# A change to a kernel

A Trainium2 kernel in Tile. Each change is traced through the code before it is run; then its result is given, and at the end why.

## The inputs

From the reference program:

~~~python
D_MODEL = 1024
BATCH = 1
SEQ = 1024
DEPTH = 1
D_SSM = 512
SSM_GROUP = 16
N_SSM_GROUPS = D_SSM // SSM_GROUP
SSM_STATE = 64
D_ATTN = D_MODEL - D_SSM
HEAD_DIM = 64
N_Q_HEADS = D_ATTN // HEAD_DIM
N_KV_HEADS = 2
Q_PER_KV = N_Q_HEADS // N_KV_HEADS
KV_DIM = N_KV_HEADS * HEAD_DIM
D_IN = D_SSM + D_ATTN + 2 * KV_DIM
WINDOW = 128
BLOCK = 128
N_BUCKETS = 32
MAX_DISTANCE = 128
D_FF = 2816
CONV_WIDTH = 3
N_MOD = 6
EPS = 1e-6
NEG_INF = -1e30
kernel_name = "hymba_s5_swa_sink_convffn_adaln"
~~~

The reference program's inputs, by name, type and shape:

~~~text
x: float32 [1, 1024, 1024]
c: float32 [1, 1024]
w_mod: float32 [1, 1024, 6144]
b_mod: float32 [1, 6144]
norm1_w: float32 [1, 1024]
w_in: float32 [1, 1024, 1280]
lam_re: float32 [1, 32, 64]
lam_im: float32 [1, 32, 64]
log_dt: float32 [1, 32]
ssm_b_re: float32 [1, 32, 64, 16]
ssm_b_im: float32 [1, 32, 64, 16]
ssm_c_re: float32 [1, 32, 16, 64]
ssm_c_im: float32 [1, 32, 16, 64]
ssm_d: float32 [1, 512]
w_glu: float32 [1, 512, 512]
b_glu: float32 [1, 512]
q_norm_w: float32 [1, 64]
k_norm_w: float32 [1, 64]
rel_bias: float32 [32, 8]
sinks: float32 [1, 8]
out_norm_ssm: float32 [1, 512]
out_norm_attn: float32 [1, 512]
w_out: float32 [1, 1024, 1024]
norm2_w: float32 [1, 1024]
w_up: float32 [1, 1024, 5632]
conv_w: float32 [1, 3, 5632]
conv_b: float32 [1, 5632]
w_down: float32 [1, 2816, 1024]
~~~

## The kernel

This version passes the check below. Parts that the changes do not touch are left out, as marked.

~~~python
import itertools
import math
from contextlib import ExitStack, contextmanager
import concourse.bass as bass
import concourse.tile as tile
from concourse import mybir
from concourse._compat import with_exitstack
F32 = mybir.dt.float32
F32R = mybir.dt.float32r
I32 = mybir.dt.int32
AF = mybir.ActivationFunctionType
ALU = mybir.AluOpType
ADD, SUB, MUL, MAX, MIN = ALU.add, ALU.subtract, ALU.mult, ALU.max, ALU.min
L = 1024
D = 1024
NG, NP, NH = 32, 64, 16
T = 8
NC_ = L // T
DH = 64
FFT = 22
VW = 383
SMALL = {}
# ... lines 23 to 30 left out
NSMALL = _off
PICK = {
# ... lines 33 to 35 left out
MOD_AT = (12, 14, 15, 13, 10, 12, 14, 12, 14, 10, 13, 15, 15, 15, 15, 12)
def pick(name, i):
    return PICK[name][i % len(PICK[name])]
# ... lines 39 to 41 left out
MAGIC = 12582912.0
# ... lines 43 to 47 left out
PI_LO = 3.1415925
@with_exitstack
def hymba_kernel(ctx, tc, xT, c, wmod, wu, wkvq, small, consts, relb, pq, wglu, wout, wup, wdn, out):
    nc = tc.nc
    pool = ctx.enter_context(tc.tile_pool(name="sb", bufs=1))
    pp = ctx.enter_context(tc.tile_pool(name="ps", bufs=1, space=bass.MemoryType.PSUM))
    dp = ctx.enter_context(tc.tile_pool(name="dr", bufs=1, space=bass.MemoryType.DRAM))
    bank = [pp.tile([128, 512], F32, name=f"bk{i}") for i in range(8)]
    SIZES = {"HA": 2048, "HB": 2048, "S16": 4128, "XQ": 4096}
    def new(tag, dt=F32):
        return pool.tile([128, SIZES.get(tag, 1024)], dt, tag=tag, name="t" + tag)
    class RT:
        def __init__(self, ap):
            self.r = ap
            self.f = ap.bitcast(F32)
        def __getitem__(self, key):
            return RT(self.r[key])
    def newr(tag):
        return RT(new(tag, F32R))
    vec, act, pol, sync = nc.vector, nc.scalar, nc.gpsimd, nc.sync
    class PE:
        def __init__(self):
            self.pinned, self.last = False, None
        def issue(self, f, a, k):
            if not self.pinned:
                return f(*a, **k)
            with (tc.issue_after(self.last) if self.last is not None else ExitStack()):
                i = f(*a, **k)
            self.last = i.ins
            return i
        def matmul(self, *a, **k):
            return self.issue(nc.tensor.matmul, a, k)
        def transpose(self, *a, **k):
            return self.issue(nc.tensor.transpose, a, k)
        @contextmanager
        def pin(self, on):
            was, self.pinned = self.pinned, on
            yield
            self.pinned = was
    pe = PE()
    def tt(eng, o, a, b, op):
        return eng.tensor_tensor(out=o, in0=a, in1=b, op=op)
    def ts(o, a, s1, op0, s2=None, op1=None):
        if s2 is None:
            vec.tensor_scalar(out=o, in0=a, scalar1=s1, scalar2=None, op0=op0)
        else:
            vec.tensor_scalar(out=o, in0=a, scalar1=s1, scalar2=s2, op0=op0, op1=op1)
    def stt(o, a, s, b, op0, op1):
        return vec.scalar_tensor_tensor(out=o, in0=a, scalar=s, in1=b, op0=op0, op1=op1)
    ENG = {"v": vec, "p": pol, "a": act}
    def cpy(e, o, i):
        if e == "a":
            act.copy(o, i)
        else:
            ENG[e].tensor_copy(out=o, in_=i)
    def split(x, src, hi_eng="a", lo_eng="v"):
        hi, lo = x
        cpy(hi_eng, hi.r, src)
        tt(ENG[lo_eng], lo.r, src, hi.f, SUB)
    def mm3(o, a, b, start, stop, chain=False):
        pe.matmul(o, a[0].r, b[0].r, start=start, stop=False, skip_group_check=chain)
        pe.matmul(o, a[0].r, b[1].r, start=False, stop=False, skip_group_check=chain)
        pe.matmul(o, a[1].r, b[0].r, start=False, stop=stop, skip_group_check=chain)
    def sl(x, cols):
        return x[0][:, cols], x[1][:, cols]
    def gh(ap):
        return ap.rearrange("p (g h) -> p g h", h=16)
    def half(t):
        return t[:, 0:512], t[:, 512:1024]
    sm = pool.tile([128, NSMALL], F32, name="sm")
    sync.dma_start(out=sm, in_=small)
    def S(name, j=0, n=None):
        o, w = SMALL[name]
        return sm[:, o + j:o + (w if n is None else j + n)]
    cn = pool.tile([128, 384], F32, name="cn")
    ident, ones, bdiag = cn[:, 0:128], cn[:, 128:256], cn[:, 256:384]
    early = new("S16")
    cact = new("X7")
    sync.dma_start(out=cact, in_=c.partition_broadcast(128))
    act.activation(out=cact, in_=cact, func=AF.Silu)
    cad = dp.tile([1024], F32, name="cad")
    sync.dma_start(out=cad, in_=cact[0:1, :])
    mod = pool.tile([128, 48], F32, name="mod")
    mods = pool.tile([128, 16], F32, name="mods")
    def emit_mod(j, st, ca):
        sync.dma_start(out=st, in_=wmod[j])
        vec.tensor_tensor_reduce(
            out=st, in0=st, in1=ca, scale=1.0, scalar=S("b_mod", j, 1), op0=MUL, op1=ADD,
            accum_out=mod[:, j:j + 1],
        )
    eps = S("eps")
    def rsqrt_mean(o, t_, ps, n):
        act.activation(out=o, in_=ps, func=AF.Abs_reciprocal_sqrt, scale=1.0 / n, bias=eps)
        act.activation(out=t_, in_=o, func=AF.Square, scale=math.sqrt(0.5 / n))
        stt(t_, ps, n * 1e-6, t_, ADD, MUL)
        stt(o, t_, -1.5, o, ADD, MUL)
    ab, na = [0], [3]
    def abank():
        ab[0] = (ab[0] + 1) % na[0]
        return bank[4 + ab[0]]
    sb_ = [0]
    def sbank():
        sb_[0] = (sb_[0] + 1) % 3
        return bank[5 + sb_[0]]
    mb = [0]
    def mbank():
        mb[0] = (mb[0] + 1) % 4
        return bank[mb[0]]
    evc = {}
    def evac(o, i, key):
        evc[key] = evc.get(key, -1) + 1
        cpy(pick("E" + key, evc[key]), o, i)
    def xtiles():
        xq = new("XQ")
        return [xq[:, k * 1024:(k + 1) * 1024] for k in range(4)] + [new(f"X{k}") for k in range(4, 8)]
    Bu = pool.tile([128, 32], F32, name="Bu")
    n1s = pool.tile([128, 8], F32, name="n1s")
    ts(n1s, S("n1w"), -1.0, MUL)
    hT, wus = [], []
    for k in range(8):
        if k < 2:
            t_ = newr(("HA", "HB")[k])
            hT.append((t_[:, 0:1024], t_[:, 1024:2048]))
        else:
            hT.append((newr(f"H{2 * k}"), newr(f"H{2 * k + 1}")))
    wux = newr("XQ")
    jt = new("A12")[:, 0:512]
    xs = [new("X4"), new("X5"), new("X6"), early[:, 3072:4096]]
    wst = None
    for k in range(8):
        xk = xs[k % 4]
        sync.dma_start(out=xk, in_=xT[k])
        emit_mod(8 + k, early[:, (k % 3) * 1024:(k % 3 + 1) * 1024], cact)
        if k % 2 == 0:
            wst = new(("W0", "A10")[k // 2 % 2])
            sync.dma_start(out=wst, in_=wu[k // 2])
        w = half(newr(f"U{k}") if k < 4 else wux[:, (k - 4) * 1024:(k - 3) * 1024])
        wus.append(w)
        split(w, wst[:, (k % 2) * 512:(k % 2) * 512 + 512])
        stt(mods[:, k:k + 1], mod[:, 8 + k:9 + k], 1.0, n1s[:, k:k + 1], ADD, MUL)
        hi, lo = hT[k]
        act.activation(out=hi.r, in_=xk, func=AF.Identity, scale=mods[:, k:k + 1])
        stt(lo.r, xk, mods[:, k:k + 1], hi.f, MUL, SUB)
        sq = new(("A11", "A1")[k % 2])
        act.activation(out=sq, in_=xk, func=AF.Square)
        if k == 0:
            sync.dma_start(out=cn, in_=consts[:, 0:384])
        for h in range(2):
            pe.matmul(bank[6 + h], ones, sq[:, h * 512:h * 512 + 512], start=(k == 0), stop=(k == 7))
        if k == 1:
            Q12, P12, Bs_t = new("W1"), new("U5"), new("U4")
            sync.dma_start(out=Q12, in_=pq[0])
            sync.dma_start(out=P12, in_=pq[1])
        for j in range(6):
            mm3(bank[j], sl(hT[k], slice(j, 1024, T)), w, k == 0, k == 7)
    rstd = new("X6")
    rc = pool.tile([128, 8], F32, name="rc")
    rtmp = new("A11")
    for h in range(2):
        hs = slice(h * 512, h * 512 + 512)
        rsqrt_mean(rstd[:, hs], rtmp[:, hs], bank[6 + h], D)
    for j in range(T):
        pe.matmul(bank[7][:, j:j + 1], rstd[0:1, j:1024:T], ones[0:1, 0:1], start=True, stop=True)
    act.copy(rc, bank[7][:, 0:8])
    U = new("S16")[:, 0:4096]
    Uv = U.rearrange("p (g d h) -> p g d h", d=8, h=16)
    def u_out(j, b):
        if pick("EU", j) == "a":
            act.activation(out=Uv[:, :, 7 - j, :], in_=gh(b), func=AF.Identity, scale=rc[:, j:j + 1])
        else:
            ts(Uv[:, :, 7 - j, :], gh(b), rc[:, j:j + 1], MUL)
    for j in range(6):
        u_out(j, bank[j])
    for j, b in ((6, bank[6]), (7, bank[0])):
        for k in range(8):
            mm3(b, sl(hT[k], slice(j, 1024, T)), wus[k], k == 0, k == 7)
        u_out(j, b)
    mst = [new("X4"), new("X5"), new("A9")]
    for k in range(8):
        emit_mod(k, mst[k % 3], cact)
    shs = pool.tile([128, 16], F32R, name="shs")
    shr = RT(shs.rearrange("p (k s) -> p k s", s=2))
    act.copy(shr.r[:, :, 0], mod[:, 0:8])
    tt(vec, shr.r[:, :, 1], mod[:, 0:8], shr.f[:, :, 0], SUB)
    def shift_u():
        b = mbank()
        for k in range(8):
            s_ = [shs[:, 2 * k + i:2 * k + i + 1].to_broadcast([128, 128]) for i in range(2)]
            pe.matmul(b, s_[0], wus[k][0].r, start=(k == 0), stop=False)
            pe.matmul(b, s_[0], wus[k][1].r, start=False, stop=False)
            pe.matmul(b, s_[1], wus[k][0].r, start=False, stop=(k == 7))
        tmp = new("A11")[:, 0:512]
        tt(vec, gh(tmp), gh(b), S("mod16").rearrange("p (o h) -> p o h", o=1).to_broadcast([128, 32, 16]), MUL)
        vec.tensor_reduce(out=Bu, in_=gh(tmp), axis=mybir.AxisListType.X, op=ADD)
    Q1, Q2 = Q12[:, 0:512], Q12[:, 512:1024]
    P1, P2 = P12[:, 0:512], P12[:, 512:1024]
    Bbt = pool.tile([128, 528], F32, name="Bbt")
    vec.memset(Bbt[:, 512:528], 0.0)
    Bb, Bsw, s5 = Bbt[:, 0:512], Bs_t[:, 0:512], Bs_t[:, 512:1024]
    V = [s5[:, i * 32:(i + 1) * 32] for i in range(12)]
    pwt = s5[:, 384:512]
    PWr = pool.tile([128, 288], F32, name="PWr").rearrange("p (g d) -> p g d", d=9)
    PWi = pool.tile([128, 288], F32, name="PWi").rearrange("p (g d) -> p g d", d=9)
    def dexp(o, x_, n_, r, p):
        ts(n_, x_, 1.0 / LN2, MUL, MAGIC, ADD)
        ts(n_, n_, -MAGIC, ADD)
        stt(r, n_, -LN2_HI, x_, MUL, ADD)
        stt(r, n_, -LN2_LO, r, MUL, ADD)
        ts(p, r, 1.0 / 5040.0, MUL)
        for q in (720.0, 120.0, 24.0, 6.0, 2.0, 1.0):
            stt(p, p, 1.0 / q, r, ADD, MUL)
        ts(n_, n_, 127.0, MIN, -127.0, MAX)
        ts(n_, n_, 127.0, ADD, 8388608.0, MUL)
        vec.tensor_copy(out=r.bitcast(I32), in_=n_)
        stt(o, p, 1.0, r, ADD, MUL)
    lr, dt, mag, th, sn, cs = V[0:6]
    ts(lr, S("lam_re"), -1e-4, MIN)
    li = S("lam_im")
    dexp(dt, S("log_dt"), V[6], V[7], V[8])
    tt(vec, V[9], dt, lr, MUL)
    dexp(mag, V[9], V[6], V[7], V[8])
    tt(vec, th, dt, li, MUL)
    def trig(o, quarter):
        n_, r = V[6], V[7]
        if quarter:
            ts(n_, th, 1.0 / (2 * math.pi), MUL, 0.25, ADD)
            ts(n_, n_, MAGIC, ADD)
        else:
            ts(n_, th, 1.0 / (2 * math.pi), MUL, MAGIC, ADD)
        ts(n_, n_, -MAGIC, ADD)
        stt(r, n_, -TP1, th, MUL, ADD)
        if quarter:
            ts(r, r, HP1, ADD)
        stt(r, n_, -TP2, r, MUL, ADD)
        if quarter:
            ts(r, r, HP2, ADD)
        stt(r, n_, -TP3, r, MUL, ADD)
        ts(r, r, PI_LO, MIN, -PI_LO, MAX)
        act.activation(out=o, in_=r, func=AF.Sin)
# ... lines 287 to 297 left out
    vec.reciprocal(out=den, in_=den)
    ts(am1, ar, -1.0, ADD)
    tt(vec, t0, am1, lr, MUL)
    tt(vec, t1, ai, li, MUL)
    tt(vec, fr, t0, t1, ADD)
    tt(vec, fr, fr, den, MUL)
    tt(vec, t0, ai, lr, MUL)
    tt(vec, t1, am1, li, MUL)
    tt(vec, fi, t0, t1, SUB)
    tt(vec, fi, fi, den, MUL)
    def cpow(dst, n, src, by):
        o = pwt[:, 0:32 * n].rearrange("p (g d) -> p g d", d=n)
        xr, xi = PWr[:, :, src:src + n], PWi[:, :, src:src + n]
        yr = PWr[:, :, by:by + 1].to_broadcast([128, 32, n])
        yi = PWi[:, :, by:by + 1].to_broadcast([128, 32, n])
        dr, di = PWr[:, :, dst:dst + n], PWi[:, :, dst:dst + n]
        tt(vec, dr, xr, yr, MUL)
        tt(vec, o, xi, yi, MUL)
        tt(vec, dr, dr, o, SUB)
        tt(vec, di, xr, yi, MUL)
        tt(vec, o, xi, yr, MUL)
        tt(vec, di, di, o, ADD)
    cpow(2, 1, 1, 1)
    cpow(3, 2, 1, 2)
    cpow(5, 4, 1, 4)
    def bg(v):
        return v.rearrange("p (g o) -> p g o", o=1).to_broadcast([128, 32, 16])
    f2, t2 = V[0], V[1]
    ts(t0, fi, S("nsgn"), MUL)
    ts(f2, fr, S("nsgn"), MUL)
    ts(t2, fi, -1.0, MUL)
    tt(vec, gh(Bb), gh(Q1), bg(fr), MUL)
    tt(vec, gh(jt), gh(Q2), bg(t0), MUL)
    tt(vec, Bb, Bb, jt, ADD)
    tt(vec, gh(Bsw), gh(Q2), bg(f2), MUL)
    tt(vec, gh(jt), gh(Q1), bg(t2), MUL)
    tt(vec, Bsw, Bsw, jt, ADD)
    act.activation(out=P1, in_=P1, func=AF.Identity, scale=S("sgn"))
    act.activation(out=P2, in_=P2, func=AF.Identity, scale=S("neg"))
    def outer(eng, o, tmp, g0, ng, nd, u, v):
        o = o.rearrange("p (g d h) -> p g d h", d=nd, h=16)
        tmp = tmp.rearrange("p (g d h) -> p g d h", d=nd, h=16)
        shp = [128, ng, nd, 16]
        def bx(w_):
            return gh(w_)[:, g0:g0 + ng, :].rearrange("p g (o h) -> p g o h", o=1).to_broadcast(shp)
        def by(w_):
            return w_[:, g0:g0 + ng, 0:nd].rearrange("p g (d o) -> p g d o", o=1).to_broadcast(shp)
        tt(eng, o, bx(u), by(PWr), MUL)
        tt(eng, tmp, bx(v), by(PWi), MUL)
        tt(eng, o, o, tmp, ADD)
    IB = [new(f"A{5 + i}") for i in range(4)]
    hp = ctx.enter_context(ExitStack())
    hp.enter_context(tc.high_priority(0))
    for i in range(4):
        tmp = new("A10") if i == 3 else IB[i + 1]
        outer(vec, IB[i], tmp, 8 * i, 8, 8, Bb, Bsw)
    hp.close()
    CAt = [new(f"A{i}") for i in range(5)]
    for i in range(4):
        outer(vec, CAt[i][:, 0:1008], CAt[i + 1][:, 0:1008], 7 * i, 7, 9, P1, P2)
    for q in range(2):
        outer(vec, CAt[4][:, q * 288:(q + 1) * 288], CAt[4][:, 600:888], 28 + 2 * q, 2, 9, P1, P2)
    def CA(g):
        return CAt[g // 7][:, (g % 7) * 144:(g % 7 + 1) * 144]
    sA, sB = new("X4"), new("X5")
    scr = [(sA[:, 0:512], sB[:, 0:512]), (sA[:, 512:1024], sB[:, 512:1024])]
    kq = pool.tile([128, 1], F32, name="kq")
    stt(kq, S("qw"), 0.125, S("kw"), MUL, MUL)
    kk = newr("XQ")
    KH, KL = [kk[:, 0:1024], kk[:, 1024:2048]], [kk[:, 2048:3072], kk[:, 3072:4096]]
    vtok = new("A11")
    qx = new("X7")
    qn = []
    bcol = pool.tile([128, 6], F32, name="bcol")
    brow = pool.tile([2, 128 * 2], F32, name="brow")
    def head_w(t):
        wst = new("W0")
        sync.dma_start(out=wst, in_=wkvq[t])
        w = (newr(f"U{2 * (t % 2)}"), newr(f"U{2 * (t % 2) + 1}"))
        split(w, wst)
        if t >= 2:
            qn.append(new(("W1", "U4", "U5")[t - 2]) if t < 5 else qx)
        b, b2, r = abank(), abank(), brow[:, (t % 2) * 128:(t % 2 + 1) * 128]
        for k in range(8):
            ks = slice(k * 128, k * 128 + 128)
            pe.matmul(b[0:2, 0:128], shs[:, 2 * k:2 * k + 2], w[0].r[:, ks], start=(k == 0), stop=False)
            pe.matmul(b[0:2, 0:128], shs[:, 2 * k:2 * k + 2], w[1].r[:, ks], start=False, stop=(k == 7))
        vec.tensor_copy(out=r, in_=b[0:2, 0:128])
        with pe.pin(False):
            pe.matmul(b2[:, 0:1], r, ones[0:2, 0:1], start=True, stop=True)
        vec.tensor_copy(out=bcol[:, t:t + 1], in_=b2[:, 0:1])
        return w
    def head_mm(b, w, k, hs):
        mm3(b, sl(w, slice(k * 128, k * 128 + 128)), sl(hT[k], hs), k == 0, k == 7)
    def head_out(t, h, b):
        hs = slice(h * 512, h * 512 + 512)
        dst = (qx if t < 2 else qn[t - 2])[:, hs]
        bc = bcol[:, t:t + 1]
        tt(vec, dst, b, rstd[:, hs], MUL)
        if t == 1:
            act.activation(out=dst, in_=dst, func=AF.Identity, bias=bc)
            b2 = abank()
            for q in range(4):
                pe.transpose(b2[:, q * 128:(q + 1) * 128], dst[:, q * 128:(q + 1) * 128], ident)
            evac(vtok[:, hs], b2, "V")
            return
        sq, rs = scr[h]
        act.activation(out=sq, in_=dst, func=AF.Square, bias=bc)
        b2 = abank()
        pe.matmul(b2, bdiag, sq, start=True, stop=True)
        rsqrt_mean(rs, sq, b2, DH)
        stt(dst, dst, bc, rs, ADD, MUL)
        if t == 0:
            ts(dst, dst, kq, MUL)
            for kv in range(2):
                p0, p1 = slice(kv * 64, kv * 64 + 64), slice(64 - kv * 64, 128 - kv * 64)
                kh, kl = KH[kv][:, hs], KL[kv][:, hs]
                act.copy(kh.r[p0, :], dst[p0, :])
                act.copy(kh.r[p1, :], dst[p0, :])
                tt(vec, kl.r[p0, :], dst[p0, :], kh.f[p0, :], SUB)
                vec.tensor_copy(out=kl.r[p1, :], in_=kl.f[p0, :])
    halves = [slice(0, 512), slice(512, 1024)]
    def head(t):
        w = head_w(t)
        yield
        for h in range(2):
            b = mbank()
            for k in range(8):
                head_mm(b, w, k, halves[h])
                if k == 7:
                    with pe.pin(False):
                        head_out(t, h, b)
                yield
    pst = ExitStack()
    pst.enter_context(pe.pin(True))
    shift_u()
    h0 = itertools.chain(*[head(t) for t in range(4)])
    next(h0)
    WJt = [new(f"A{9 + i}") for i in range(4)]
    def emit_wj(i):
        b = abank()
        for q in range(4):
            g = 4 * i + q
            pe.transpose(b[:, q * 128:(q + 1) * 128], IB[g // 8][:, (g % 8) * 128:(g % 8 + 1) * 128], ident)
        evac(WJt[i // 2][:, (i % 2) * 512:(i % 2 + 1) * 512], b, "W")
    UTt = [None] * 4
    def emit_ut(i):
        if i % 2 == 0:
            UTt[i // 2] = new(f"A{5 + i // 2}")
        b = abank()
        for q in range(4):
            g = 4 * i + q
            pe.transpose(b[:, q * 128:(q + 1) * 128], U[:, g * 128:(g + 1) * 128], ident)
        for q in range(4):
            g = 4 * i + q
            act.activation(out=UTt[i // 2][:, (g % 8) * 128:(g % 8 + 1) * 128], in_=b[:, q * 128:(q + 1) * 128], func=AF.Identity, bias=Bu[:, g:g + 1])
    for i0, n_ in ((0, 4), (4, 2), (6, 2)):
        for i in range(i0, i0 + n_):
            emit_wj(i)
        for i in range(i0, i0 + n_):
            emit_ut(i)
    def UT(g):
        return UTt[g // 8][:, (g % 8) * 128:(g % 8 + 1) * 128]
    def WJ(g):
        return WJt[g // 8][:, (g % 8) * 128:(g % 8 + 1) * 128]
    scan = new("S16")
    SR = scan[:, 0:2064].rearrange("p (g c) -> p g c", c=129)
    SI = scan[:, 2064:4128].rearrange("p (g c) -> p g c", c=129)
    for i in range(4):
        br_, bi_ = abank(), abank()
        for q in range(4):
            for par in range(2):
                g = 2 * (4 * i + q) + par
                ps = slice(par * 64, par * 64 + 64)
                pe.matmul(br_[ps, q * 128:(q + 1) * 128], WJ(g)[:, 0:64], UT(g), start=True, stop=True)
                pe.matmul(bi_[ps, q * 128:(q + 1) * 128], WJ(g)[:, 64:128], UT(g), start=True, stop=True)
        next(h0)
        evac(SR[:, 4 * i:4 * i + 4, 1:129], br_.rearrange("p (g c) -> p g c", c=128), "I")
        if i != 1:
            next(h0)
        evac(SI[:, 4 * i:4 * i + 4, 1:129], bi_.rearrange("p (g c) -> p g c", c=128), "I")
    vec.memset(SR[:, :, 0:1], 0.0)
    vec.memset(SI[:, :, 0:1], 0.0)
    pst.close()
    em, mid = new("A9"), new("A10")
    rb = em[0:32, 128:136]
    mask = em[:, 256:384]
    vd = dp.tile([8, 128 * VW], F32, name="vd")
    vdv = vd.rearrange("h (p v) -> p h v", v=VW)
    sync.dma_start(out=em[0:32, 0:128], in_=consts[0:32, 384:512])
    sync.dma_start(out=rb, in_=relb)
    pol.memset(mask, -1e30)
    kd = dp.tile([16, 32, 240], F32, name="kd")
    kz = em[0:16, 512:624]
    pol.memset(kz, 0.0)
    sync.dma_start(out=kd[:, :, 0:112], in_=kz.rearrange("p (o x) -> p o x", o=1).to_broadcast([16, 32, 112]))
    rbk = [abank(), abank()]
    for h in range(8):
        pe.matmul(rbk[h // 4][:, (h % 4) * 128:(h % 4 + 1) * 128], rb[:, h:h + 1].to_broadcast([32, 128]),
                  em[0:32, 0:128], start=True, stop=True)
    for j in range(2):
        act.copy(mid[:, j * 512:(j + 1) * 512], rbk[j])
    mk = mask.rearrange("p (o v) -> p o v", o=1)
    sync.dma_start(out=vdv[:, :, 0:128], in_=mk.to_broadcast([128, 8, 128]))
    sync.dma_start(out=vdv[:, :, 256:VW], in_=mk[:, :, 0:127].to_broadcast([128, 8, 127]))
    sync.dma_start(out=vdv[:, :, 128:256], in_=mid.rearrange("p (h v) -> p h v", h=8))
    ka = new("A12")
    kav = ka.rearrange("p (i d h) -> p i d h", d=8, h=16)
    for i2 in range(2):
        b = abank()
        for i1 in range(4):
            for q in range(4):
                g = 8 * q + 4 * i2 + i1
                pe.matmul(b[32 * q:32 * q + 32, i1 * 128:(i1 + 1) * 128], Bbt[:, g * 16:g * 16 + 32], CA(g)[:, 0:128],
                          start=True, stop=True, tile_position=(0, 32 * q))
        evac(ka[:, i2 * 512:(i2 + 1) * 512], b, "K")
    ddv = pool.tile([128, 128], F32, name="ddt").rearrange("p (i h) -> p i h", h=16)
    tt(vec, ddv, S("dskip").rearrange("p (i o) -> p i o", o=1).to_broadcast([128, 8, 16]),
       S("eye16").rearrange("p (o h) -> p o h", o=1).to_broadcast([128, 8, 16]), MUL)
    tt(vec, kav[:, :, 0, :], kav[:, :, 0, :], ddv, ADD)
    for q in range(4):
        sync.dma_start(out=kd[:, 8 * q:8 * q + 8, 112:240],
                       in_=ka[32 * q:32 * q + 16, :].rearrange("p (g x) -> p g x", x=128))
    Tb = [new("A9").rearrange("p (h j) -> p h j", h=4), new("A10").rearrange("p (h j) -> p h j", h=4)]
    for kv in range(2):
        flat = vd[4 * kv:4 * kv + 4, 127:127 + 128 * (VW - 1)]
        sync.dma_start(out=Tb[kv], in_=flat.rearrange("h (p v) -> p h v", v=VW - 1)[:, :, 0:256])
    with pe.pin(True):
        for _ in range(17):
            next(h0, None)
    for _ in h0:
        pass
    last = [(t, w, h, mbank()) for t, w in [(t, head_w(t)) for t in (4, 5)] for h in range(2)]
# ... lines 531 to 535 left out
    ep = pool.tile([128, 14 * 16], F32, name="ep")
# ... lines 537 to 541 left out
        vec.tensor_copy(out=er[0][ps, :], in_=PWr[ps, par:32:2, 8])
        vec.tensor_copy(out=ei[0][ps, :], in_=PWi[ps, par:32:2, 8])
# ... lines 544 to 549 left out
    def cmac(l, dst, src, n):
        step = max(1, 512 // n)
        for g0 in range(0, 16, step):
            g1 = min(16, g0 + step)
            shp = [128, g1 - g0, n]
            tp = bank[7][:, 0:(g1 - g0) * n].rearrange("p (g c) -> p g c", c=n)
            e_r = er[l][:, g0:g1].rearrange("p (g o) -> p g o", o=1).to_broadcast(shp)
            e_i = ei[l][:, g0:g1].rearrange("p (g o) -> p g o", o=1).to_broadcast(shp)
# ... lines 558 to 570 left out
    QS = {}
# ... lines 572 to 586 left out
    def WI(g):
        return WIt[g // 16][:, (g % 16) * 128:(g % 16 + 1) * 128]
# ... lines 589 to 592 left out
        vec.tensor_copy(out=a_[64:128], in_=b_[0:64])
# ... lines 594 to 596 left out
    for i in range(8):
        b = bank[int(pick("YB", i))]
        for q in range(4):
            g = 4 * i + q
            o = b[:, q * 128:(q + 1) * 128]
            st = (SI if g % 2 else SR)[:, g // 2, 0:128]
            pe.matmul(o, UT(g), WI(g), start=True, stop=False)
            pe.matmul(o, st, CA(g)[:, 16:144], start=False, stop=True)
        zo = zc[i // 2].rearrange("p (t g h) -> p g t h", t=8, h=16)[:, 4 * (i % 2):4 * (i % 2) + 4]
        yb = b.rearrange("p (g t h) -> p g t h", t=8, h=16)
        gelus.append(act.activation(out=zo, in_=yb, func=AF.Gelu_apprx_tanh).ins)
    zTt = new("S16")
    zT = [zTt[:, m * 1024:(m + 1) * 1024] for m in range(4)]
    for m in range(4):
        zv = zT[m].rearrange("p (c t) -> p t c", t=8)
        for q2 in range(2):
            b = sbank()
            for q in range(4):
                t_ = 4 * q2 + q
                pe.transpose(b[:, q * 128:(q + 1) * 128], zc[m][:, t_ * 128:t_ * 128 + 128], ident)
            evac(zv[:, 4 * q2:4 * q2 + 4, :], b.rearrange("p (t c) -> p t c", t=4), "Z")
    cact2 = new("X4")
    sync.dma_start(out=cact2, in_=cad.partition_broadcast(128))
    for j in range(16, 24):
        emit_mod(j, new(f"X{5 + j % 3}"), cact2)
    zs = {}
    for h in range(2):
# ... lines 624 to 635 left out
    bw = pool.tile([128, 8], F32, name="bw")
# ... lines 637 to 640 left out
    bg2 = pool.tile([128, 4], F32, name="bg2")
    ts(bg2, S("b_glu"), 0.5, MUL)
    for h in range(2):
        hs = slice(h * 512, h * 512 + 512)
        for n in range(4):
            b = sbank()
# ... lines 647 to 649 left out
            act.activation(out=sg, in_=b, func=AF.Tanh, scale=0.5, bias=bg2[:, n:n + 1])
            stt(zT[n][:, hs], sg, 1.0, zT[n][:, hs], ADD, MUL)
        acc, sq = half(new("A8"))
        for n in range(4):
            src = zT[n][:, hs]
            act.activation(out=(sq if n else acc), in_=src, func=AF.Square)
            if n:
                tt(vec, acc, acc, sq, ADD)
        b = sbank()
        pe.matmul(b, ones, acc, start=True, stop=True)
        rsqrt_mean(rss, sq, b, 2048)
        for n in range(4):
            src = zT[n][:, hs]
            stt(src, src, bw[:, n:n + 1], rss, MUL, MUL)
            mx[n, h] = half(newr(f"A{n + 4 * h}"))
            split(mx[n, h], src)
    def branch_norm(h):
# ... lines 667 to 670 left out
        for m in range(1, 4):
            act.activation(out=sq, in_=src[m], func=AF.Square)
            tt(vec, acc, acc, sq, ADD)
        b = bank[(7, 0)[h]]
        pe.matmul(b, ones, acc, start=True, stop=True)
        rsqrt_mean(rs, yt, b, 512)
        for m in range(4):
            yo = (yt, sq)[m % 2]
            stt(yo, src[m], bw[:, 4 + m:5 + m], rs, MUL, MUL)
            mx[4 + m, h] = half(newr(f"H{8 + 4 * h + m}"))
            split(mx[4 + m, h], yo)
    hp = ctx.enter_context(ExitStack())
    hp.enter_context(tc.high_priority(0))
    yT = [[new(f"U{2 * h + j}").rearrange("p (i t) -> p i t", i=2) for j in range(2)] for h in range(2)]
    att = pool.tile([128, 16 * 20], F32, name="att")
    for n in range(8):
        av = bank[2]
        for kv in range(2):
            u = 2 * n + kv
            w_ = 256 if n else 128
            k0 = (n - 1) * 128 if n else 0
            P = new(("H4", "H5", "A12")[u % 3])[:, 0:4 * w_].rearrange("p (i j) -> p i j", i=4)
            PT = new(("H6", "H7")[u % 2])
            m_, ng, su, es, rd = [att[:, 20 * u + 4 * z:20 * u + 4 * z + 4] for z in range(5)]
            for i2 in range(2):
                b = bank[i2]
                for i1 in range(2):
                    o = b[:, i1 * 256:i1 * 256 + w_]
# ... lines 699 to 708 left out
            tt(vec, es, S("sink", 4 * kv, 4), m_, SUB)
            with tc.issue_after(gelus[7]):
                act.activation(out=es, in_=es, func=AF.Exp)
                for i in range(4):
                    act.activation(out=P[:, i, :], in_=P[:, i, :], func=AF.Exp, bias=ng[:, i:i + 1],
                                   accum_out=su[:, i:i + 1])
            tt(vec, rd, su, es, ADD)
            unit.append(vec.reciprocal(out=rd, in_=rd).ins)
            tt(ENG[pick("PM", u)], P, P, rd.rearrange("p (i o) -> p i o", o=1).to_broadcast([128, 4, w_]), MUL)
            nb = w_ // 128
            for kb in range(nb):
                b = bank[3 + kb]
                for i in range(4):
                    pe.transpose(b[:, i * 128:(i + 1) * 128], P[:, i, kb * 128:kb * 128 + 128], ident)
# ... lines 723 to 730 left out
        if n % 4 == 3:
            branch_norm(n // 4)
    hp.close()
    xq = new("XQ")
    x = [xq[:, k * 1024:(k + 1) * 1024] for k in range(4)] + [new(f"X{k}") for k in range(4, 8)]
    ld = [0]
    slots = [("U0", "U1"), ("U4", "U5"), ("U0", "U1")]
    slots += [(("U4", "U5"), ("U2", "U3"), ("U0", "U1"))[i % 3] for i in range(5)]
    def wload(src):
        i = ld[0]
        ld[0] += 1
        st = new("W0" if i < 4 else f"W{i % 2}")
        sync.dma_start(out=(st if len(src.shape) == 2 else st.rearrange("p (d c) -> p d c", d=2)), in_=src)
        w = (newr(slots[i][0]), newr(slots[i][1]))
        split(w, st)
        return w
    n2s = pool.tile([128, 8], F32, name="n2s")
    ts(n2s, S("n2w"), -1.0, MUL)
    wo2 = wout.rearrange("d p (b c) -> b p d c", b=2)
    def proj(d, h, br_i, b, w):
        for k in range(4):
            mm3(b, sl(w, slice((d % 2) * 512 + k * 128, (d % 2) * 512 + k * 128 + 128)), mx[4 * br_i + k, h], k == 0, k == 3)
        hs = slice(h * 512, h * 512 + 512)
        g1 = mod[:, 16 + d:17 + d]
        if br_i == 0:
            i = act.activation(out=x[d][:, hs], in_=b, func=AF.Identity, scale=g1)
            pol.dma_start(out=x[d][:, hs], in_=xT[d][:, hs], accum_op=ADD)
            return i
        return stt(x[d][:, hs], b, g1, x[d][:, hs], MUL, ADD)
    ma = new("S16")
    cact3 = ma[:, 0:1024]
    sync.dma_start(out=cact3, in_=cad.partition_broadcast(128))
    mst = [ma[:, 1024 * i:1024 * i + 1024] for i in (1, 2, 3)]
    order = (4, 5, 6, 7, 0, 1, 2, 3)
    wS = {}
    for i, d in enumerate(order):
        if i % 2 == 0:
            st = new("W0")
            sync.dma_start(out=st.rearrange("p (d c) -> p d c", d=2), in_=wo2[0, :, d:d + 2])
            t_ = newr(("HA", "HB")[(i // 2 + 1) % 2])
            w = (t_[:, 0:1024], t_[:, 1024:2048])
            split(w, st)
        wS[d] = w
        for h in range(2 if d > 3 else 1):
            proj(d, h, 0, bank[5 + h], w)
        for q in (2 * i, 2 * i + 1):
            with tc.issue_after(unit[MOD_AT[q]]):
                emit_mod(24 + q, mst[q % 3], cact3)
    for k in range(8):
        stt(mods[:, 8 + k:9 + k], mod[:, 32 + k:33 + k], 1.0, n2s[:, k:k + 1], ADD, MUL)
    ht, A = {}, {}
    def spots(*tags):
        out_ = []
        for tag in tags:
            t_ = newr(tag)
            out_ += [half(t_[:, i:i + 1024]) for i in range(0, min(4096, SIZES.get(tag, 1024)), 1024)]
        return out_
    def normed(k, h, rs):
        t_ = ht[k, h]
        stt(t_, x[k][:, h * 512:h * 512 + 512], mods[:, 8 + k:9 + k], rs, MUL, MUL)
        act.activation(out=t_, in_=t_, func=AF.Identity, bias=mod[:, 24 + k:25 + k])
    def operand(i, k, v):
        split(A[i][k], v, "a", "v")
# ... lines 794 to 797 left out
    def raw(f, which):
        i = ri[0]
        ri[0] += 1
        t_ = new(raws[i] if i < LEADS else (("X4", "W0"), ("X5", "W1"))[which][f % 2])
        sync.dma_start(out=t_, in_=wup[f + FFT * which])
        wraw[f, which] = half(t_)
    def weight(f, i):
        i_ = wi_[0]
# ... lines 806 to 826 left out
    M = {}
    CHAIN = {6: 1, 7: 1, 4: 1, 3: 5}
    def product(f, i):
        M[f, i] = M[f, CHAIN[i]] if i in CHAIN else free.pop(0)
        b = bank[M[f, i]]
        for k in range(4):
            mm3(b, sl(wp[f, i], slice(k * 128, k * 128 + 128)), A[i][k], k == 0 and i not in CHAIN, k == 3, i in CHAIN)
    xd = [dp.tile([128, 1024], F32, name=f"xd{d}") for d in range(8)]
    gd = [dp.tile([128, 1024], F32, name=f"gd{f}") for f in range(FFT)]
    accs = {}
    def attn_out(d, h):
        hs = slice(h * 512, h * 512 + 512)
        if d == 0:
            accs[h] = half(new(("H6", "A4")[h]))
        acc, sq = accs[h]
        if d % 2 == 0:
            accs["w"] = wload(wo2[1, :, d:d + 2])
        done = proj(d, h, 1, sbank() if h == 0 else mbank(), accs["w"])
        sync.dma_start(out=xd[d][:, hs], in_=x[d][:, hs])
        if d == 0:
            act.activation(out=acc, in_=x[d][:, hs], func=AF.Square)
        else:
            sq = ((sq,) + tuple(spare[h]))[d % 3]
            act.activation(out=sq, in_=x[d][:, hs], func=AF.Square)
            tt(vec, acc, acc, sq, ADD)
        return done.ins
    def rms(h):
        acc, sq = accs[h]
        pe.matmul(bank[4], ones, acc, start=True, stop=True)
        rsqrt_mean(sq, acc, bank[4], D)
        tags = ("H4", "H5", "H6", "H7") if h else ("A0", "A1", "A2", "A3")
        for k, t_ in enumerate([q for tag in tags for q in half(new(tag))]):
            ht[k, h] = t_
        return sq
    lead, LEADS = 2, 4
    pst = ExitStack()
    pst.enter_context(pe.pin(True))
    spare = {0: half(new("H7"))}
    for d in range(8):
        with tc.issue_after(unit[15]):
            attn_out(d, 0)
    for d in range(lead):
        proj(d, 1, 0, sbank(), wS[d])
    rs = rms(0)
    A[1], A[2] = spots("S16"), spots("A9", "A10", "A11", "A12")
    jobs = [lambda k=k: (normed(k, 0, rs), operand(1 + k // 4, k % 4, ht[k, 0])) for k in range(8)]
    jobs += [lambda f=f: (weight(f, 1), weight(f, 2)) for f in range(LEADS)]
    for d in range(lead, 12):
        if d == 4:
            spare[1] = half(new("A7"))
        after = attn_out(d - 4, 1) if d > 3 else proj(d, 1, 0, sbank(), wS[d]).ins
        with tc.issue_after(after):
            if jobs:
                jobs.pop(0)()
# ... lines 881 to 883 left out
    def took(f, i):
        b = bank[M[f, i]]
        if i == 1:
            uv[f] = new("H6" if f % 2 else "A8")
# ... lines 888 to 894 left out
        elif i == 7:
            ug[f] = new("H7")
            c21, c22 = half(ug[f])
            act.copy(c21, b)
            tt(vec, c22, c21, bank[M[f, 5]], ADD)
        elif i == 4:
            act.copy(half(ug[f])[0], b)
# ... lines 902 to 915 left out
    A[5], A[3], A[6] = spots("HA", "HB"), spots("H8", "H9", "H10", "H11"), spots("H12", "H13", "H14", "H15")
# ... lines 917 to 927 left out
    weight(0, 6)
    A[7] = spots("A4", "A5", "A6", "A7")
    for k in range(4):
        operand(7, k, ht[k, 1])
    weight(0, 7)
    for k in range(4):
        tt(vec, ht[k + 4, 1], ht[k + 4, 0], ht[k + 4, 1], SUB)
    A[4] = spots("A0", "A1", "A2", "A3")
    for k in range(4):
        operand(4, k, ht[k + 4, 1])
    weight(0, 4)
    weight(0, 3)
    cw = S("conv_w")
    def conv(t_, tl, src):
        act.activation(out=t_, in_=src, func=AF.Identity, scale=cw[:, 88 + tl:89 + tl], bias=S("conv_b", tl, 1))
        for lag in (1, 2):
            o = 44 * (2 - lag) + tl
            stt(t_[:, lag:1024], src[:, 0:1024 - lag], cw[:, o:o + 1], t_[:, lag:1024], MUL, ADD)
    g2m = mod[:, 40:48]
    homes = [("H4", "H5", "X4", "X5"), ("S16",), ("A9", "A10", "A11", "A12"), ("HA", "HB"),
             ("H12", "H13", "H14", "H15"), ("A4", "A5", "A6", "A7"), ("A0", "A1", "A2", "A3"),
             ("H8", "H9", "H10", "H11"), ("S16",), ("A9", "A10", "A11", "A12"), ("H4", "H5", "X4", "X5")]
    cn_ = {"slot": 0, "split": 0}
    DEST = {1: (0, 0), 2: (0, 0), 3: (1, 0), 6: (1, 0), 5: (1, 1), 7: (1, 1), 4: (0, 1)}
    G, W = {}, {}
    def fetch(p):
        ts_ = [t_[:, i:i + 1024] for tag in homes[p] for t_ in (new(tag),) for i in range(0, min(4096, SIZES.get(tag, 1024)), 1024)]
        for j in range(2):
            sync.dma_start(out=ts_[j], in_=gd[2 * p + j])
            sync.dma_start(out=ts_[2 + j], in_=wdn[2 * p + j])
            for h in range(2):
                G[p, h, j] = ts_[j][:, h * 512:h * 512 + 512]
                W[p, j, h] = ts_[2 + j][:, h * 512:h * 512 + 512]
    def mixed(v):
        r_ = half(newr(SLOTS[cn_["slot"] % len(SLOTS)]))
        cn_["slot"] += 1
        split(r_, v, "a", "vvp"[cn_["split"] % 3])
        cn_["split"] += 1
        return r_
    SLOTS = ("U0", "U1", "U4", "U5", "U2", "U3", "A8", "H7", "H6")
# ... lines 968 to 989 left out
    def mix_next():
        if len(ready) < len(steps):
            c_, i, p = steps[len(ready)]
            ready.append(operands(i, p))
    def put(i, banks, ds, last):
        h, dd = DEST[i]
        for d in ds:
# ... lines 997 to 999 left out
            if (k, h) in touched:
                stt(o, bank[banks[d]], sc, o, MUL, ADD)
            else:
                act.activation(out=o, in_=bank[banks[d]], func=AF.Identity, scale=sc)
                touched.add((k, h))
            if last and i in (2, 3, 7, 4):
# ... lines 1006 to 1012 left out
    AHEAD = 7
    for n_, (f, i) in enumerate(seq):
        if (f, i) not in M:
            product(f, i)
        took(f, i)
        while todo and seq.index(todo[0]) <= n_ + AHEAD and n_ >= 3:
            weight(*todo.pop(0))
        if i == 5 and f == 1:
            pst.close()
        if i == 4:
            tg = new("X7")
            conv(tg, FFT + f, ug[f])
            act.activation(out=tg, in_=tg, func=AF.Silu)
        elif i == 3:
# ... lines 1027 to 1033 left out
            elif 4 <= f < 12:
                with tc.issue_after(kept.ins):
                    emit_mod(36 + f, new("H5"), cact4)
        if f == FFT - 2 and i == 3:
            fetch(0)
# ... lines 1039 to 1043 left out
    xq = new("XQ")
    xo = [xq[:, k * 1024:(k + 1) * 1024] for k in range(4)] + [new(t_) for t_ in ("W0", "W1", "X6", "X7")]
    fetch_at = {5: 3, 8: 4, 12: 5, 16: 6, 24: 7, 28: 8, 33: 9, 46: 10}
    XL = {21: (0, 1, 2, 3), 30: (4, 5, 6, 7)}
    XP = {24: 0, 25: 1, 26: 2, 27: 3, 33: 4, 34: 5, 35: 6, 36: 7}
    xt, pend, touched, banks = {}, None, set(), {}
    np_ = 0
    AH = 3
    for s_, (c_, i, p) in enumerate(steps):
# ... lines 1053 to 1055 left out
        if s_ in fetch_at:
            with tc.issue_after(kept.ins):
                fetch(fetch_at[s_])
        if s_ in XL:
            for k in XL[s_]:
                xt[k] = new(("H4", "H5", "X4", "X5")[k % 4])
                sync.dma_start(out=xt[k], in_=xd[k])
        if s_ in XP:
# ... lines 1064 to 1071 left out
        if not end:
            for d in range(4):
                mm3(bank[now[d]], sl(ready[s_][0], slice(d * 128, d * 128 + 128)), ready[s_][1],
                    p == ps_[0] and new_, p == ps_[-1], not new_)
        elif p == ps_[-1]:
            for d in range(4):
                for j, q_ in enumerate(ps_):
                    w_, g_ = ready[s_ - len(ps_) + 1 + j]
                    mm3(bank[now[d]], sl(w_, slice(d * 128, d * 128 + 128)), g_, False, j == len(ps_) - 1, True)
                put(i, now, (d,), True)
        if p == ps_[1] and pend:
# ... lines 1083 to 1085 left out
def _layout(inp):
# ... lines 1087 to 1090 left out
    def kt(w, cols):
        return w[:, cols].reshape(8, 128, len(cols)).transpose(1, 0, 2).reshape(128, 8 * len(cols))
    w_in = g["w_in"][0]
    tiles = [list(range(1024, 1152)), list(range(1152, 1280))]
# ... lines 1095 to 1099 left out
    def cols(v, n):
        return v.reshape(n, 128).T
    sm = np.zeros((128, NSMALL), f)
    def put(name, a):
        o, w = SMALL[name]
        sm[:a.shape[0], o:o + w] = a
# ... lines 1106 to 1128 left out
    put("mod16", np.tile(np.eye(16, dtype=f), (8, 1)))
    put("eye16", np.tile(np.eye(32, 16, dtype=f), (4, 1)))
# ... lines 1131 to 1161 left out
def kernel(**inputs):
# ... lines 1163 to 1169 left out
    for i, a in enumerate(_layout(inputs)):
        arrays[f"in_{i}_dram"] = a
        args.append(nc.dram_tensor(f"in_{i}_dram", a.shape, _mybir.dt.from_np(a.dtype), kind="ExternalInput").ap())
    args.append(nc.dram_tensor("out_0_dram", (8, 128, 1024), _mybir.dt.float32, kind="ExternalOutput").ap())
    with _tile.TileContext(nc, schedule_with_timeline_sim=True) as tc:
        hymba_kernel(tc, *args)
    r = _run(nc, [arrays], core_ids=[0])
    return _np.ascontiguousarray(r.results[0]["out_0_dram"].reshape(1024, 1024).T)[None]
~~~

## The check

Each version is built for the chip and then run in the instruction-level simulator with its race detector on. The run must end, and the outputs must be finite and agree with the reference within bounds. A version can fail by a data race, a semaphore race, a deadlock, NaN or inf, wrong values, a read of memory that it has not written, or a refusal by the build. The simulator fills memory that was never written with NaN and refuses most reads of bytes that still belong to an earlier tile. Tile gives a tile its slot at its first write; tiles of one tag take their slots in the order in which the code first writes them, while other ready work may be reordered; a deadlock over slots is found when the kernel is built.

## Change 1, to the kernel above

~~~diff
--- before.py
+++ after.py
@@ -140,7 +140,7 @@
         act.activation(out=o, in_=ps, func=AF.Abs_reciprocal_sqrt, scale=1.0 / n, bias=eps)
         act.activation(out=t_, in_=o, func=AF.Square, scale=math.sqrt(0.5 / n))
         stt(t_, ps, n * 1e-6, t_, ADD, MUL)
-        stt(o, t_, -1.5, o, ADD, MUL)
+        return stt(o, t_, -1.5, o, ADD, MUL)
     ab, na = [0], [3]
     def abank():
         ab[0] = (ab[0] + 1) % na[0]
@@ -205,7 +205,7 @@
     rtmp = new("A11")
     for h in range(2):
         hs = slice(h * 512, h * 512 + 512)
-        rsqrt_mean(rstd[:, hs], rtmp[:, hs], bank[6 + h], D)
+        normed1 = rsqrt_mean(rstd[:, hs], rtmp[:, hs], bank[6 + h], D).ins
     for j in range(T):
         pe.matmul(bank[7][:, j:j + 1], rstd[0:1, j:1024:T], ones[0:1, 0:1], start=True, stop=True)
     act.copy(rc, bank[7][:, 0:8])
@@ -222,9 +222,10 @@
         for k in range(8):
             mm3(b, sl(hT[k], slice(j, 1024, T)), wus[k], k == 0, k == 7)
         u_out(j, b)
-    mst = [new("X4"), new("X5"), new("A9")]
-    for k in range(8):
-        emit_mod(k, mst[k % 3], cact)
+    mst = [new("X4"), new("X5"), new("A0")]
+    with tc.issue_after(normed1):
+        for k in range(8):
+            emit_mod(k, mst[k % 3], cact)
     shs = pool.tile([128, 16], F32R, name="shs")
     shr = RT(shs.rearrange("p (k s) -> p k s", s=2))
     act.copy(shr.r[:, :, 0], mod[:, 0:8])
@@ -236,7 +237,7 @@
             pe.matmul(b, s_[0], wus[k][0].r, start=(k == 0), stop=False)
             pe.matmul(b, s_[0], wus[k][1].r, start=False, stop=False)
             pe.matmul(b, s_[1], wus[k][0].r, start=False, stop=(k == 7))
-        tmp = new("A11")[:, 0:512]
+        tmp = new("A1")[:, 0:512]
         tt(vec, gh(tmp), gh(b), S("mod16").rearrange("p (o h) -> p o h", o=1).to_broadcast([128, 32, 16]), MUL)
         vec.tensor_reduce(out=Bu, in_=gh(tmp), axis=mybir.AxisListType.X, op=ADD)
     Q1, Q2 = Q12[:, 0:512], Q12[:, 512:1024]
@@ -344,21 +345,15 @@
             return w_[:, g0:g0 + ng, 0:nd].rearrange("p g (d o) -> p g d o", o=1).to_broadcast(shp)
         tt(eng, o, bx(u), by(PWr), MUL)
         tt(eng, tmp, bx(v), by(PWi), MUL)
-        tt(eng, o, o, tmp, ADD)
+        return tt(eng, o, o, tmp, ADD).ins
     IB = [new(f"A{5 + i}") for i in range(4)]
     hp = ctx.enter_context(ExitStack())
     hp.enter_context(tc.high_priority(0))
     for i in range(4):
         tmp = new("A10") if i == 3 else IB[i + 1]
-        outer(vec, IB[i], tmp, 8 * i, 8, 8, Bb, Bsw)
+        with tc.issue_after(normed1):
+            built = outer(vec, IB[i], tmp, 8 * i, 8, 8, Bb, Bsw)
     hp.close()
-    CAt = [new(f"A{i}") for i in range(5)]
-    for i in range(4):
-        outer(vec, CAt[i][:, 0:1008], CAt[i + 1][:, 0:1008], 7 * i, 7, 9, P1, P2)
-    for q in range(2):
-        outer(vec, CAt[4][:, q * 288:(q + 1) * 288], CAt[4][:, 600:888], 28 + 2 * q, 2, 9, P1, P2)
-    def CA(g):
-        return CAt[g // 7][:, (g % 7) * 144:(g % 7 + 1) * 144]
     sA, sB = new("X4"), new("X5")
     scr = [(sA[:, 0:512], sB[:, 0:512]), (sA[:, 512:1024], sB[:, 512:1024])]
     kq = pool.tile([128, 1], F32, name="kq")
@@ -451,11 +446,12 @@
         for q in range(4):
             g = 4 * i + q
             act.activation(out=UTt[i // 2][:, (g % 8) * 128:(g % 8 + 1) * 128], in_=b[:, q * 128:(q + 1) * 128], func=AF.Identity, bias=Bu[:, g:g + 1])
-    for i0, n_ in ((0, 4), (4, 2), (6, 2)):
-        for i in range(i0, i0 + n_):
-            emit_wj(i)
-        for i in range(i0, i0 + n_):
-            emit_ut(i)
+    for i in range(8):
+        emit_ut(i)
+        if i == 3:
+            next(h0)
+    for i in range(8):
+        emit_wj(i)
     def UT(g):
         return UTt[g // 8][:, (g % 8) * 128:(g % 8 + 1) * 128]
     def WJ(g):
@@ -471,7 +467,8 @@
                 ps = slice(par * 64, par * 64 + 64)
                 pe.matmul(br_[ps, q * 128:(q + 1) * 128], WJ(g)[:, 0:64], UT(g), start=True, stop=True)
                 pe.matmul(bi_[ps, q * 128:(q + 1) * 128], WJ(g)[:, 64:128], UT(g), start=True, stop=True)
-        next(h0)
+        if i:
+            next(h0)
         evac(SR[:, 4 * i:4 * i + 4, 1:129], br_.rearrange("p (g c) -> p g c", c=128), "I")
         if i != 1:
             next(h0)
@@ -479,6 +476,16 @@
     vec.memset(SR[:, :, 0:1], 0.0)
     vec.memset(SI[:, :, 0:1], 0.0)
     pst.close()
+    CAt = [new(f"A{i}") for i in range(5)]
+    later = ExitStack()
+    later.enter_context(tc.issue_after(built))
+    for i in range(4):
+        outer(vec, CAt[i][:, 0:1008], CAt[i + 1][:, 0:1008], 7 * i, 7, 9, P1, P2)
+    for q in range(2):
+        outer(vec, CAt[4][:, q * 288:(q + 1) * 288], CAt[4][:, 600:888], 28 + 2 * q, 2, 9, P1, P2)
+    later.close()
+    def CA(g):
+        return CAt[g // 7][:, (g % 7) * 144:(g % 7 + 1) * 144]
     em, mid = new("A9"), new("A10")
     rb = em[0:32, 128:136]
     mask = em[:, 256:384]
~~~

### Trace

1. The diff in order.
 - `rsqrt_mean` now returns its last `stt`. No buffer changes.
 - `normed1` takes the `.ins` of that `stt`, on the Vector queue.
 - `mst` third slot: tag `A9` becomes `A0`. The eight `emit_mod` calls go under `issue_after(normed1)`.
 - `shift_u`'s `tmp`: tag `A11` becomes `A1`.
 - `outer` returns `.ins`. The four `IB` builds run under `issue_after(normed1)`, and the last is kept as `built`. The `CAt` block (tags `A0` to `A4`) leaves this place.
 - The interleaved `emit_wj`/`emit_ut` loop becomes eight `emit_ut`, with a `next(h0)` after i = 3, then eight `emit_wj`. Tags `A5` to `A8` and `A9` to `A12`, banks 4 to 6.
 - The scan loop skips its first `next(h0)` at i = 0.
 - The `CAt` block and `CA` come back after `pst.close()`, under `issue_after(built)`.

2. `normed1`. The loop `for h in range(2)` leaves the h = 1 instruction. `stt` already returns the instruction, and `.ins` is used the same way elsewhere (`attn_out`). The instruction is a Vector one, so `issue_after` adds edges only for Vector instructions in the block: the `tensor_tensor_reduce` in `emit_mod` and the `tensor_tensor` calls in `outer`. Does `normed1` depend on any of them? It needs `bank[7]`, the sums of `sq`, and these depend on `xT`. No path leads back from `mod[:, 0:8]` or `IB`. This closes.

3. Tags `A0` and `A1`. The printed code gives no tile to `A0` before `mst`. `mst[2]` is used for k = 2 and 5. The next `A0` tile is `CAt[0]`, now first written after `pst.close()`, and no later line reads `mst`. `A1` was `sq` for odd k in the load loop, last k = 7, read by the `ones` matmuls into `bank[6]` and `bank[7]`. `tmp` is first written later in `shift_u`, read by `tensor_reduce`, and `CAt[1]` follows it. Old accessors all precede the new tile's first write in code. This closes.

4. The trip count of `h0`. Before: one call, then 2 + 1 + 2 + 2 = 7, in all 8. After: one, one after `emit_ut(3)`, then at i = 0 one, i = 1 one, i = 2 two, i = 3 two, in all 8. `head(0)` has 1 + 16 yields, so only its first half is reached, and no `qn` tile (`W1`, `U4`, `U5`) is made there. The moved `CAt` block reads `P1`, `P2` in `P12`, tag `U5`, whose successor is `qn` of t = 4, later in code. This closes.

5. The reordered loop. The tiles are these.
 `IB = [new(f"A{5 + i}") for i in range(4)]` takes `A5`, `A6`, `A7`, `A8`.
 `UTt[i // 2] = new(f"A{5 + i // 2}")` takes the same four tags. The pool has `bufs=1`, so `A5` has one slot.
 Question: when `emit_ut(0)` writes `UTt[0]`, has every accessor of `IB[0]` been issued?
 Readers of `IB[0]` are `IB[g // 8]` with g = 4i + q < 8, so `emit_wj(0)` and `emit_wj(1)`. In the old loop, group (0, 4) ran `emit_wj(0..3)` before `emit_ut(0..3)`: g 0 to 15, so `IB[0]` and `IB[1]` were finished before `A5` and `A6` were rewritten. Groups (4, 2) and (6, 2) did the same for `A7` and `A8`. That interleaving was the release order of the four slots. In the new loop `emit_wj(0)` stands after all eight `emit_ut`.

6. Could the scheduler run the `emit_wj` transposes first, so that the slots come free? PE is pinned: `pst.enter_context(pe.pin(True))` is open from before `shift_u` until after the scan loop, and `issue` puts each pinned PE instruction behind `self.last`. The `emit_wj(0)` transposes therefore stand behind those of `emit_ut(7)` in the PE queue.
 Banks by hand: `abank` turns over three banks, `na = [3]`. Take the bank of `emit_ut(0)` as a; `emit_ut(1)` has b, `emit_ut(2)` has c, and `emit_ut(3)` has a again. (The `next(h0)` after i = 3 runs `head_mm`, which writes an `mbank` bank and takes no `abank`.)
 First trip: the transposes of `emit_ut(0)` fill a. Its `act.activation(out=UTt[0]...)` is the first write of `UTt[0]`, so it needs slot `A5`.
 `IB[0]` holds `A5` until its last accessors, the transposes of `emit_wj(0)` and `emit_wj(1)`.
 `emit_ut(3)`: its transposes overwrite a, so they wait for the activations of `emit_ut(0)`, the readers of a.
 `emit_wj(0)`: its transposes wait, by the pin, for those of `emit_ut(3)`.
 The ring closes: activation of `emit_ut(0)` → release of `IB[0]` → transposes of `emit_wj(0)` → transposes of `emit_ut(3)` → activation of `emit_ut(0)`.

7. Is there a way around the ring without the pin? `emit_wj(0)` is the ninth `abank` user in this loop and its bank is that of `emit_ut(2)` and `emit_ut(5)`. Its transposes must follow the reads of `emit_ut(5)`, whose own write waits on the activation of `emit_ut(2)`, which fills `UTt[1]` in `A6`, held by `IB[1]` until `emit_wj(2)` and `emit_wj(3)`. So bank reuse alone closes a ring too. No second slot exists.
 Could the new tile take `A5` early and overwrite `IB[0]`, a wrong value or refused read instead? A slot comes free through a release that waits on all accessors of the old tile, and those include the later transposes. So the write cannot go ahead.

8. Middle and last trips. `emit_ut(4)` needs `A7`, held by `IB[2]` until `emit_wj(4)`, `emit_wj(5)`. `emit_ut(6)` needs `A8`, held by `IB[3]` until `emit_wj(6)`, `emit_wj(7)`. All four slots show the same inversion.

9. The remaining places. `CAt` moved: `CA` is first called in the `ka` loop and in the `WI`/`CA` matmuls, after the new definition. `A1` to `A4` have no other live tile there. `PWr`, `PWi`, `P1`, `P2` are written long before. `built` is the last `IB` addition, earlier in code than the block, and nothing that it needs waits for the block, so that edge adds no cycle. `WJt` tags `A9` to `A12` follow `jt` (`A12`), `rtmp` (`A11`) and the `A10` scratch of the fourth `outer`, all earlier. These close.

10. Weighing. The moves of `mst`, `tmp` and `CAt` hold. The reversed loop asks for `A5` to `A8` for `UTt` while `IB` still has unissued readers that the pinned PE order and the three rotating banks put behind those very writes. It does not depend on timing, and is met while the schedule is built, before any run. Forecast: a deadlock over slots.

Verdict before the run: it deadlocks (chance of passing: 3 in 100).

### Result

The version deadlocked.

~~~text
DeadlockException: Deadlock detected!
Tile tA5_643 (needed by I-648, InstActivation from kernel.py::448) is waiting for a slot of tag 'A5' of pool 'sb' (bufs=1); all of that tag's slots are held by tA5_561.
Tile tS16_754 (needed by I-845, InstMemset from kernel.py::476) is waiting for a slot of tag 'S16' of pool 'sb' (bufs=1); all of that tag's slots are held by tS16_382.
Tile tA6_660 (needed by I-665, InstActivation from kernel.py::448) is waiting for a slot of tag 'A6' of pool 'sb' (bufs=1); all of that tag's slots are held by tA6_562.
Tile tW0_1176 (needed by I-1177, InstDMACopy from kernel.py::370) is waiting for a slot of tag 'W0' of pool 'sb' (bufs=1); all of that tag's slots are held by tW0_1086.
Tile tU0_1088 (needed by I-1090, InstTensorCopy from kernel.py::100) is waiting for a slot of tag 'U0' of pool 'sb' (bufs=1); all of that tag's slots are held by tU0_616.
If the tiles on a line above must be live at the same time, raise bufs= for their tag or give some of them another tag.
  line 1181, in kernel: with _tile.TileContext(nc, schedule_with_timeline_sim=True) as tc:
~~~

## Trying a fix

Steps 5 and 6 found this: tA5_643 and tA6_660 are `UTt[0]` and `UTt[1]`, and holders tA5_561 and tA6_562 are `IB[0]` and `IB[1]`. A repair must give `UTt` slots that do not wait for `IB`; moving `CAt` left A0 to A3 available.

~~~diff
--- before.py
+++ after.py
@@ -439,5 +439,5 @@
     def emit_ut(i):
         if i % 2 == 0:
-            UTt[i // 2] = new(f"A{5 + i // 2}")
+            UTt[i // 2] = new(f"A{i // 2}")
         b = abank()
         for q in range(4):
@@ -477,5 +477,5 @@
     vec.memset(SI[:, :, 0:1], 0.0)
     pst.close()
-    CAt = [new(f"A{i}") for i in range(5)]
+    CAt = [new(f"A{i}") for i in (5, 6, 7, 8, 4)]
     later = ExitStack()
     later.enter_context(tc.issue_after(built))
~~~

`UTt` now follows only `mst[2]`, `tmp` and earlier tiles, all finished without `emit_wj`. `CAt` takes A5 to A8 after the `emit_wj` transposes, and keeps A4. The nine tags and the space total are unchanged. The S16, W0 and U0 lines look like consequences of the stopped PE order. The remaining risk is a left-out tile, likely among `zc`, relying on when A0 to A3 come free; the shift is at most four groups. Chance of passing: 85 in 100.

The patched version passed the check.

The run confirms the new tags; the patched version passed the check and was not run on a chip. It cures the fault and keeps the new order. "A repair must give `UTt` slots that do not wait for `IB`" is too strong: the kernel before the change kept `UTt` in the `IB` tags, ran the `emit_wj` readers first, and passed. Given up is building `CAt[0]` to `CAt[3]` before the `emit_wj` transposes. The remark on `zc` guessed at left-out lines. Neither hunk was tested alone.

## Why change 1 failed

With `bufs=1`, a tag's next tile takes the slot only after every accessor of the old one, so those accessors have to be able to issue without the new tile's first write. Before the change, each `emit_wj` group came ahead of the `emit_ut` group that took its `IB` slots. After it, the slot release, the pin and the bank turn together close the ring of step 6.

On a chip. The build stops while the instructions are being ordered, so no program exists and nothing reaches a chip.

The trace in hindsight. The forecast was right, by the real cause. Steps 5 and 6 decided it, and both hold.

Step 7 states its second ring tersely: it closes because `emit_wj(3)` takes the bank of `emit_wj(0)`. The message settles `A5` and `A6`; it does not name the `A7` and `A8` inversions of step 8.

The patched version ran the moved `mst` and `tmp` of step 3 as the change wrote them, and the later place of `CAt` from step 9 with other tags for its first four tiles. Its pass also bears out that the `S16`, `W0` and `U0` entries were consequences, since no line of theirs was edited. No deciding step rested on left-out lines.

To carry over. When a change reorders work whose tiles share the slots of a tag, check that every accessor of the old tile can still issue without the first write of the new tile that takes its slot, counting pinned engine order and bank reuse as edges.
